# Differential-attention heads: softmax normalisation with lambda folded into the inverse sums, and a split hand-over of prompt and sample probabilities from VectorE through the PE transposes to the ScalarE copies

A Trainium2 kernel in raw Bass, reviewed for correctness before it was run.

## The reference

~~~python
import math
import jax
import jax.numpy as jnp
from jax import lax
import numpy as np
D_MODEL = 2048
BATCH = 1
SEQ = 256
DEPTH = 1
DEC_BATCH = 1
DEC_SEQ = 64
PAST_LEN = 512
CHUNK = 64
Q_BLOCK = 128
EPS = 1e-6
NEG_INF = -1e30
D_FF = 5632
DA_HEADS = 8
DA_HALF = 64
DA_HEAD_DIM = 2 * DA_HALF
DA_WIDTH = DA_HEADS * DA_HEAD_DIM
MLA_HEADS = 8
Q_LORA = 512
KV_LORA = 256
QK_NOPE = 128
QK_ROPE = 64
QK_HEAD = QK_NOPE + QK_ROPE
V_HEAD = 128
MLA_WIDTH = MLA_HEADS * V_HEAD
MIX_WIDTH = DA_WIDTH + MLA_WIDTH
IN_COLS = 3 * DA_WIDTH + Q_LORA + KV_LORA + QK_ROPE
ROPE_THETA = 10000.0
kernel_name = "hymba_diffattn_mla_macaron_stream"
def _rmsnorm(x, g):
    xf = x.astype(jnp.float32)
    y = xf * lax.rsqrt(jnp.mean(xf * xf, axis=-1, keepdims=True) + EPS)
    return (y * g.astype(jnp.float32)).astype(x.dtype)
def _swiglu(x, w_gate, w_up, w_down):
    return (jax.nn.silu(x @ w_gate) * (x @ w_up)) @ w_down
def _alibi_slopes(n):
    return jnp.asarray(np.array([2.0 ** (-8.0 * (i + 1) / n) for i in range(n)], np.float32))
def _rope(x, pos):
    half = x.shape[-1] // 2
    inv = ROPE_THETA ** (-jnp.arange(half, dtype=jnp.float32) / half)
    ang = pos.astype(jnp.float32)[:, None] * inv[None, :]
    cos = jnp.cos(ang)[:, None, :]
    sin = jnp.sin(ang)[:, None, :]
    xf = x.astype(jnp.float32)
    x1, x2 = xf[..., :half], xf[..., half:]
    return jnp.concatenate([x1 * cos - x2 * sin, x1 * sin + x2 * cos], axis=-1).astype(x.dtype)
def _chunk_mask(qpos, kpos):
    return (kpos[None, :] // CHUNK) <= (qpos[:, None] // CHUNK)
def _diff_attn_core(q, qpos, k, v, kpos, lam, slopes):
    mask = _chunk_mask(qpos, kpos)
    dist = jnp.abs(qpos[:, None] - kpos[None, :]).astype(jnp.float32)
    bias = -slopes[:, None, None] * dist[None]
    scale = DA_HALF ** -0.5
    def probs(qa, ka):
        s = jnp.einsum("bqhd,bkhd->bhqk", qa, ka, preferred_element_type=jnp.float32) * scale + bias
        return jax.nn.softmax(jnp.where(mask, s, NEG_INF), axis=-1)
    a = probs(q[..., :DA_HALF], k[..., :DA_HALF]) - lam * probs(q[..., DA_HALF:], k[..., DA_HALF:])
    return jnp.einsum("bhqk,bkhd->bqhd", a.astype(v.dtype), v)
def _mla_core(q, qpos, k, v, kpos):
    mask = _chunk_mask(qpos, kpos)
    s = jnp.einsum("bqhd,bkhd->bhqk", q, k, preferred_element_type=jnp.float32) * (QK_HEAD ** -0.5)
    p = jax.nn.softmax(jnp.where(mask, s, NEG_INF), axis=-1)
    return jnp.einsum("bhqk,bkhd->bqhd", p.astype(v.dtype), v)
def _attend(fn, q, qpos, blocked):
    if not blocked:
        return fn(q, qpos)
    B, T = q.shape[0], q.shape[1]
    nb = T // Q_BLOCK
    qb = jnp.moveaxis(q.reshape((B, nb, Q_BLOCK) + q.shape[2:]), 1, 0)
    pb = qpos.reshape(nb, Q_BLOCK)
    out = lax.map(lambda a: fn(a[0], a[1]), (qb, pb))
    return jnp.moveaxis(out, 0, 1).reshape((B, T) + out.shape[3:])
def _token_mix(h, qpos, past, w_in, lq1, lk1, lq2, lk2, da_subln, q_norm, w_uq,
               kv_norm, w_ukv, w_out, layer_idx, blocked):
    B, T, _ = h.shape
    z = h @ w_in
    o1, o2, o3 = DA_WIDTH, 2 * DA_WIDTH, 3 * DA_WIDTH
    o4, o5 = o3 + Q_LORA, o3 + Q_LORA + KV_LORA
    da_q = z[..., :o1].reshape(B, T, DA_HEADS, DA_HEAD_DIM)
    da_k = z[..., o1:o2].reshape(B, T, DA_HEADS, DA_HEAD_DIM)
    da_v = z[..., o2:o3].reshape(B, T, DA_HEADS, DA_HEAD_DIM)
    c_q = z[..., o3:o4]
    c_kv = _rmsnorm(z[..., o4:o5], kv_norm)
    k_r = _rope(z[..., o5:][:, :, None, :], qpos)[:, :, 0, :]
    q_m = (_rmsnorm(c_q, q_norm) @ w_uq).reshape(B, T, MLA_HEADS, QK_HEAD)
    q_m = jnp.concatenate([q_m[..., :QK_NOPE], _rope(q_m[..., QK_NOPE:], qpos)], axis=-1)
    if past is None:
        k_all, v_all, ckv_all, kr_all = da_k, da_v, c_kv, k_r
        kpos = qpos
    else:
        ck, cv, cckv, ckr = past
        k_all = jnp.concatenate([ck, da_k], axis=1)
        v_all = jnp.concatenate([cv, da_v], axis=1)
        ckv_all = jnp.concatenate([cckv, c_kv], axis=1)
        kr_all = jnp.concatenate([ckr, k_r], axis=1)
        kpos = jnp.arange(ck.shape[1] + T, dtype=jnp.int32)
    Tk = k_all.shape[1]
    lam_init = 0.8 - 0.6 * math.exp(-0.3 * layer_idx)
    lam = (jnp.exp(jnp.sum(lq1.astype(jnp.float32) * lk1.astype(jnp.float32)))
           - jnp.exp(jnp.sum(lq2.astype(jnp.float32) * lk2.astype(jnp.float32))) + lam_init)
    slopes = _alibi_slopes(DA_HEADS)
    out_da = _attend(lambda qb, pb: _diff_attn_core(qb, pb, k_all, v_all, kpos, lam, slopes),
                     da_q, qpos, blocked)
    out_da = _rmsnorm(out_da, da_subln) * (1.0 - lam_init)
    kv = (ckv_all @ w_ukv).reshape(B, Tk, MLA_HEADS, QK_NOPE + V_HEAD)
    k_m = jnp.concatenate(
        [kv[..., :QK_NOPE], jnp.broadcast_to(kr_all[:, :, None, :], (B, Tk, MLA_HEADS, QK_ROPE))], axis=-1)
    v_m = kv[..., QK_NOPE:]
    out_mla = _attend(lambda qb, pb: _mla_core(qb, pb, k_m, v_m, kpos), q_m, qpos, blocked)
    merged = jnp.concatenate([out_da.reshape(B, T, DA_WIDTH), out_mla.reshape(B, T, MLA_WIDTH)], axis=-1)
    return merged @ w_out, (da_k, da_v, c_kv, k_r)
def _trunk(x, qpos, caches, w, blocked):
    (ffn1_norm, ffn1_w_gate, ffn1_w_up, ffn1_w_down, mix_norm, w_in,
     lq1, lk1, lq2, lk2, da_subln, q_norm, w_uq, kv_norm, w_ukv, w_out,
     ffn2_norm, ffn2_w_gate, ffn2_w_up, ffn2_w_down, final_norm) = w
    states = []
    for l in range(DEPTH):
        x = x + 0.5 * _swiglu(_rmsnorm(x, ffn1_norm[l]), ffn1_w_gate[l], ffn1_w_up[l], ffn1_w_down[l])
        past = None if caches is None else (caches[0][l], caches[1][l], caches[2][l], caches[3][l])
        y, st = _token_mix(_rmsnorm(x, mix_norm[l]), qpos, past, w_in[l], lq1[l], lk1[l], lq2[l], lk2[l],
                           da_subln[l], q_norm[l], w_uq[l], kv_norm[l], w_ukv[l], w_out[l], l, blocked)
        x = x + y
        x = x + 0.5 * _swiglu(_rmsnorm(x, ffn2_norm[l]), ffn2_w_gate[l], ffn2_w_up[l], ffn2_w_down[l])
        states.append(st)
    y = _rmsnorm(x, final_norm)
    new_state = tuple(jnp.stack([s[i] for s in states], axis=0) for i in range(4))
    return y, new_state
def setup_inputs(seed: int = 0) -> dict:
    key = jax.random.key(seed)
    ks = jax.random.split(key, 32)
    f32 = jnp.float32
    L = DEPTH
    def nrm(k, shape, scale=1.0):
        return jax.random.normal(k, shape, f32) * scale
    def gain(k, n):
        return 1.0 + 0.05 * nrm(k, (L, n))
    return {
        "x_prompt": nrm(ks[0], (BATCH, SEQ, D_MODEL)),
        "x_sample": nrm(ks[1], (DEC_BATCH, DEC_SEQ, D_MODEL)),
        "cache_da_k": nrm(ks[2], (L, DEC_BATCH, PAST_LEN, DA_HEADS, DA_HEAD_DIM)),
        "cache_da_v": nrm(ks[3], (L, DEC_BATCH, PAST_LEN, DA_HEADS, DA_HEAD_DIM)),
        "cache_mla_ckv": nrm(ks[4], (L, DEC_BATCH, PAST_LEN, KV_LORA)),
        "cache_mla_krope": nrm(ks[5], (L, DEC_BATCH, PAST_LEN, QK_ROPE)),
        "ffn1_norm": gain(ks[6], D_MODEL),
        "ffn1_w_gate": nrm(ks[7], (L, D_MODEL, D_FF), D_MODEL ** -0.5),
        "ffn1_w_up": nrm(ks[8], (L, D_MODEL, D_FF), D_MODEL ** -0.5),
        "ffn1_w_down": nrm(ks[9], (L, D_FF, D_MODEL), D_FF ** -0.5),
        "mix_norm": gain(ks[10], D_MODEL),
        "w_in": nrm(ks[11], (L, D_MODEL, IN_COLS), D_MODEL ** -0.5),
        "da_lambda_q1": nrm(ks[12], (L, DA_HALF), 0.1),
        "da_lambda_k1": nrm(ks[13], (L, DA_HALF), 0.1),
        "da_lambda_q2": nrm(ks[14], (L, DA_HALF), 0.1),
        "da_lambda_k2": nrm(ks[15], (L, DA_HALF), 0.1),
        "da_subln": gain(ks[16], DA_HEAD_DIM),
        "mla_q_norm": gain(ks[17], Q_LORA),
        "mla_w_uq": nrm(ks[18], (L, Q_LORA, MLA_HEADS * QK_HEAD), Q_LORA ** -0.5),
        "mla_kv_norm": gain(ks[19], KV_LORA),
        "mla_w_ukv": nrm(ks[20], (L, KV_LORA, MLA_HEADS * (QK_NOPE + V_HEAD)), KV_LORA ** -0.5),
        "w_out": nrm(ks[21], (L, MIX_WIDTH, D_MODEL), MIX_WIDTH ** -0.5),
        "ffn2_norm": gain(ks[22], D_MODEL),
        "ffn2_w_gate": nrm(ks[23], (L, D_MODEL, D_FF), D_MODEL ** -0.5),
        "ffn2_w_up": nrm(ks[24], (L, D_MODEL, D_FF), D_MODEL ** -0.5),
        "ffn2_w_down": nrm(ks[25], (L, D_FF, D_MODEL), D_FF ** -0.5),
        "final_norm": 1.0 + 0.05 * nrm(ks[26], (D_MODEL,)),
    }
def reference(x_prompt, x_sample, cache_da_k, cache_da_v, cache_mla_ckv, cache_mla_krope,
              ffn1_norm, ffn1_w_gate, ffn1_w_up, ffn1_w_down, mix_norm, w_in,
              da_lambda_q1, da_lambda_k1, da_lambda_q2, da_lambda_k2, da_subln,
              mla_q_norm, mla_w_uq, mla_kv_norm, mla_w_ukv, w_out,
              ffn2_norm, ffn2_w_gate, ffn2_w_up, ffn2_w_down, final_norm):
    w = (ffn1_norm, ffn1_w_gate, ffn1_w_up, ffn1_w_down, mix_norm, w_in,
         da_lambda_q1, da_lambda_k1, da_lambda_q2, da_lambda_k2, da_subln,
         mla_q_norm, mla_w_uq, mla_kv_norm, mla_w_ukv, w_out,
         ffn2_norm, ffn2_w_gate, ffn2_w_up, ffn2_w_down, final_norm)
    pos_p = jnp.arange(x_prompt.shape[1], dtype=jnp.int32)
    y_prompt, st_p = _trunk(x_prompt, pos_p, None, w, True)
    past_len = cache_da_k.shape[2]
    pos_s = past_len + jnp.arange(x_sample.shape[1], dtype=jnp.int32)
    y_sample, st_s = _trunk(x_sample, pos_s,
                            (cache_da_k, cache_da_v, cache_mla_ckv, cache_mla_krope), w, False)
    new_da_k_p, new_da_v_p, new_ckv_p, new_kr_p = st_p
    new_da_k_s, new_da_v_s, new_ckv_s, new_kr_s = st_s
    return (y_prompt, y_sample, new_da_k_p, new_da_v_p, new_ckv_p, new_kr_p,
            new_da_k_s, new_da_v_s, new_ckv_s, new_kr_s)
_drawn_inputs = setup_inputs
def setup_inputs(seed=0):
    import zlib
    import numpy as np
    out = dict(_drawn_inputs(seed))
    spreads = {}
    factors = {'cache_mla_krope': 2.711, 'da_lambda_q2': 8.0, 'mla_q_norm': 8.0, 'ffn2_norm': 3.25}
    for name, (base, spread) in spreads.items():
        noise = np.random.default_rng([zlib.crc32(name.encode()), seed]).standard_normal(out[name].shape)
        drawn = base * np.exp(spread * noise) if base else spread * noise
        out[name] = jnp.asarray(drawn.astype(out[name].dtype))
    for name, factor in factors.items():
        out[name] = (out[name] * factor).astype(out[name].dtype)
    return out
~~~

## The kernel before

This version passed the check below.

Parts that the change does not touch are left out, as marked.

~~~python
from contextlib import ExitStack
import numpy as np
import concourse.bass as bass
from concourse import mybir
F32 = mybir.dt.float32
F32R = mybir.dt.float32r
ALU = mybir.AluOpType
ACT = mybir.ActivationFunctionType
AX_X = mybir.AxisListType.X
P = 128
D = 2048
KT = D // P
SEQ = 256
DEC = 64
T = SEQ + DEC
PAST = 512
CHUNK = 64
KEYS = PAST + DEC
F = 5632
UC = 512
UK = 4
PARTS = F // UC
HEADS = 8
DH = 128
HALF = 64
QL = 512
KVL = 256
ROPE = 64
QKH = DH + ROPE
ROPE_THETA = 10000.0
EPS = 1e-6
LAM_INIT = 0.2
JOB_CC, JOB_CTOK, JOB_KV = 20, 23, 26
DA_SCALE = HALF ** -0.5
MLA_SCALE = QKH ** -0.5
NEG = -1e30
BIG = 1e30
SLOPES = [2.0 ** (-8.0 * (i + 1) / HEADS) for i in range(HEADS)]
HB = 4
RAW_SLOTS = 4
SPLIT_SLOTS = 2
TOK = [(0, P), (P, P), (SEQ, DEC)]
NTOK = T + PAST
Y_JOBS = [(j, t, r0, rows) for j in range(4) for t, (r0, rows) in enumerate(TOK)]
C_ID, C_STACK, C_SWAP = 0, 128, 192
C_COS, C_SIN, C_DIST, C_DISTS, C_ALL = 320, 640, 960, 1344, 1920
G_F1, G_MIX, G_F2, G_FIN, G_SUB, G_Q, G_KV, G_ALL = 0, 16, 32, 48, 64, 65, 69, 71
FFN_UNITS, FFN_GROUPS = 12 * PARTS, 6 * PARTS
U_Z = FFN_UNITS
U_OA = U_Z + 32
U_UQ = U_OA + 4
U_OA2 = U_UQ + 3
U_UKV = (U_OA2 + 2, U_OA2 + 4)
U_OA3 = (U_OA2 + 3, U_OA2 + 5)
U_OB = U_OA2 + 6
U_F2 = U_OB + 8
U_END = U_F2 + FFN_UNITS
GR_Z = FFN_GROUPS
GR_OA = GR_Z + 8
GR_UQ = GR_OA + 2
GR_ROPE = GR_UQ + 3
GR_OA2 = GR_ROPE + 1
GR_OA3 = GR_OA2 + 1
GR_OB = GR_OA3 + 1
GR_F2 = GR_OB + 8
H_STEPS = PARTS - 1 + 4
Z_COLS = [0, 1024, 2048, 512, 1536, 2560, 3072, 3584]
Z_WIDTH = [UC] * 7 + [KVL + ROPE]
Z_TILE = [3, 0, 1, 2]
W_ALL = 15488
X_TOK, S_ROWS, S_LROWS = 0, 11904, 12032
F_GS, F_H, F_SQ, F_ACC, F_V, F_T = 6144, 7424, 8704, 9984, 11264, 11584
# ... lines 73 to 75 left out
M_QN, M_QR, M_KN, M_WUV, M_VM, M_KR, M_P, M_AT = 0, 2560, 3840, 5120, 7168, 10752, 11584, 12992
M_CQ, M_CKV, M_KRAW, M_SQ, M_V, M_Y, M_T, M_CTOK = 0, 3840, 4480, 4800, 6080, 6400, 6720, 11584
M_QABS, M_QRD = 14400, 14976
M_SQ2, M_CCT, M_CCKV, M_CKR, M_RT = 7168, 8704, 9728, 12608, 13120
M_WUKT, M_OLAT = M_P, M_AT + 768
M_CNEW, M_CTNEW = 8192, 8320
JOB_HB = 9
J_UKT, J_K, J_QABS, J_V = (0, 1), (2, 3, 5, 6), 4, (7, 8)
PW, DPW = 1344, 1408
PH = SEQ + P
SEGS = [(0, SEQ), (PH, SEQ), (SEQ, P), (PH + SEQ, P), (2 * PH, KEYS)]
KV_COLS = [(0, 0, KVL + ROPE), (KVL + ROPE, KVL, ROPE)]
Y_TOK = 0
Y_FIRST = 8
def build(nc, x_prompt, x_sample, cache_k, cache_v, cache_ckv, cache_kr,
# ... lines 91 to 96 left out
    with ctx:
        def sb(name, shape, dt):
            return ctx.enter_context(nc.sbuf_tensor(name, shape, dt))
        def sem(name):
            return ctx.enter_context(nc.semaphore(name))
# ... lines 102 to 114 left out
        lamin = sb("lamin", [HALF, 6], F32)
        lam = sb("lam", [P, 10], F32)
        tok = sb("tok", [P, 12], F32)
        xs = sb("xs", [P, 12], F32)
        stat = sb("stat", [P, 2, 20], F32)
        ps = ctx.enter_context(nc.psum_tensor("ps", [P, 8, 512], F32))
        ident = tab[:, C_ID:C_ID + P]
        id_in = sem("id_in")
        tab_in = sem("tab_in")
# ... lines 124 to 143 left out
        x_turned = sem("x_turned")
        x_copied = sem("x_copied")
        x_hi = sem("x_hi")
        x_lo = sem("x_lo")
        x_sums = sem("x_sums")
        x_mean = sem("x_mean")
        x_root = sem("x_root")
        x_spread = sem("x_spread")
        x_rstd = sem("x_rstd")
        mov_hi_done = sem("mov_hi_done")
        mov_lo_done = sem("mov_lo_done")
        squared = sem("squared")
        sq_added = sem("sq_added")
        norm_folded = sem("norm_folded")
        sum_ready = sem("sum_ready")
        mean_ready = sem("mean_ready")
        root_ready = sem("root_ready")
        rstd_ready = sem("rstd_ready")
        silu_done = sem("silu_done")
        gate_scaled = sem("gate_scaled")
        up_tile = sem("up_tile")
        h_tile = sem("h_tile")
        h_hi_done = sem("h_hi_done")
        h_lo_done = sem("h_lo_done")
        job_ready = sem("job_ready")
        job_drained = sem("job_drained")
        qd_zero = sem("qd_zero")
        qd_set = sem("qd_set")
        scores_ready = sem("scores_ready")
        biased = sem("biased")
        max_ready = sem("max_ready")
        exp_done = sem("exp_done")
        rows_ready = sem("rows_ready")
        at_ready = sem("at_ready")
        at_copied = sem("at_copied")
        fill_ready = sem("fill_ready")
        fill_drained = sem("fill_drained")
        pad_zero = sem("pad_zero")
        olat_ready = sem("olat_ready")
        olat_copied = sem("olat_copied")
        o_ready = sem("o_ready")
        o_split = sem("o_split")
        o_copied = sem("o_copied")
        o_hi_done = sem("o_hi_done")
        o_lo_done = sem("o_lo_done")
        lam_sq = sem("lam_sq")
        lam_sum = sem("lam_sum")
        lam_exp = sem("lam_exp")
        lam_ready = sem("lam_ready")
        n_sq = sem("n_sq")
        n_folded = sem("n_folded")
        n_sum = sem("n_sum")
        n_mean = sem("n_mean")
        n_root = sem("n_root")
        n_out = sem("n_out")
        n_hi = sem("n_hi")
        n_lo = sem("n_lo")
        swap_ready = sem("swap_ready")
        roped = sem("roped")
        c_ready = sem("c_ready")
        k_stored = sem("k_stored")
        v_stored = sem("v_stored")
        ctok_stored = sem("ctok_stored")
        y_stored = sem("y_stored")
        down_tile = sem("down_tile")
        y_tile = sem("y_tile")
        sq_tile = sem("sq_tile")
# ... lines 211 to 284 left out
        def score_seg(at, width, b=0):
            if at >= 768:
                return ps[:, b + 2:b + 4, :].rearrange("p a b -> p (a b)")[:, at - 768:at - 768 + width]
            return ps[:, b + at // PH, at % PH:at % PH + width]
        def block_of(w, r0, c0, width=UC):
            return w[0, bass.ds(r0, UK * P), bass.ds(c0, width)].rearrange("(k p) c -> p k c", p=P)
# ... lines 291 to 389 left out
        def _(pool):
# ... lines 391 to 398 left out
            def add_squares(e):
                for q in range(1, 4):
# ... lines 401 to 403 left out
                    pool.tensor_tensor(wk(F_ACC, 4 * T), wk(F_ACC, 4 * T), wk(F_SQ, 4 * T),
                                       ALU.add).then_inc(sq_added, 1)
            def scale_gate(f, i):
                pool.wait_ge(silu_done, PARTS * f + 1 + i)
                pool.tensor_tensor(wk3(F_GS, 4, T), wk3(F_GS, 4, T), R4, ALU.mult).then_inc(gate_scaled, 1)
            def store_tokens(at, width, col, dst_prompt, dst_sample, stored):
                for t, (r0, rows) in enumerate(TOK):
                    dst = (dst_prompt[r0:r0 + rows, col:col + width] if t < 2
# ... lines 412 to 450 left out
        def _(act):
# ... lines 452 to 462 left out
            def next_hi(s, i=0):
                if s + 1 < U_END:
                    hi(s + 1, i, KV_COLS if U_Z + 28 <= s + 1 < U_Z + 32 else None)
            def moving_hi(e, q, col):
                for j in range(4 * q, 4 * q + 4):
                    last = act.activation(mov_hi[:, j, :], xT[:, j, :], ACT.Copy, scale=gains[:, col + j:col + j + 1])
# ... lines 469 to 623 left out
            def z_steps(z):
                for j in range(4):
# ... lines 626 to 631 left out
                    if z == 1 and j == 2:
                        act.wait_ge(lam_sum, 1)
                        act.activation(lam[:, 0:2], ps[:, 0, 0:2], ACT.Exp).then_inc(lam_exp, 1)
                    if z in (2, 5):
                        job_steps(z // 3, j)
# ... lines 637 to 641 left out
            def exps(c, src, p, scale):
                act.wait_ge(max_ready, c + 1)
                st = stat[:, c % 2, :]
                for k, (a, w) in enumerate(SEGS):
                    last = act.activation(wk(p + a, w), src(a, w), ACT.Exp, bias=st[:, 5 + k:6 + k],
                                          scale=scale, accum_out=st[:, 10 + k:11 + k])
                last.then_inc(exp_done, 1)
            def norm_root(k, v, y, n):
                act.wait_ge(n_mean, k)
                act.activation(wk(y, n), wk(v, n), ACT.Sqrt).then_inc(n_root, 1)
            def da_exps(h):
                p = p_at(h)
                exps(h, lambda a, w: wk(p + a, w), p, 1.0)
            def job_steps(hf, j):
                if j == 1:
                    for t, (r0, rows) in enumerate(TOK):
                        n = 10 * hf + t
                        drain_job(n, wk(D_KTOK + UC * t, UC, slice(0, rows)), ps[0:rows, job_bank(n), :])
                if j == 2:
                    for hh in range(HB):
                        n = 10 * hf + 3 + hh
                        drain_job(n, wk(D_CKT + PAST * hh, PAST), ps[:, job_bank(n), :])
                    act.wait_ge(qd_zero, hf + 1)
                    act.wait_ge(drained, GR_Z + 3 * hf + 1)
                    for half in range(2):
                        d = slice(HALF * half, HALF * half + HALF)
                        last = act.copy(wk3(D_QD, 4, P, d)[:, :, DEC * half:DEC * half + DEC],
                                        wk3(D_QT, 4, T, d)[:, :, SEQ:T])
                    last.then_inc(qd_set, 1)
                if j == 3:
                    da_exps(HB * hf)
            for hf in range(2):
                for z in range(3 * hf, 3 * hf + 3):
                    z_steps(z)
                if hf == 1:
                    act.wait_ge(v_stored, 16 * 3)
                for t, (r0, rows) in enumerate(TOK):
                    n = 10 * hf + 7 + t
                    drain_job(n, wk(D_VTOK + UC * t, UC), ps[:, job_bank(n), :])
                def da_copy(h):
                    act.wait_ge(at_ready, h + 1)
                    b = 4 * hf
                    act.copy(wk(D_AT, 384), ps[:, b, 0:384])
                    act.copy(wk(D_AT + 384, 512), ps[:, b + 1, :])
                    act.copy(wk(D_AT + 896, P), ps[:, b, 384:512]).then_inc(at_copied, 1)
                h0 = HB * hf
                da_copy(h0)
                da_exps(h0 + 1)
                da_exps(h0 + 2)
                da_copy(h0 + 1)
                da_exps(h0 + 3)
                da_copy(h0 + 2)
                next_hi(U_Z + 4 * (3 * hf + 3))
                da_copy(h0 + 3)
                act.wait_ge(o_copied, h0 + HB)
                act.activation(wk(D_KT, 4 * T), wk(D_QT, 4 * T), ACT.Square).then_inc(n_sq, 1)
            def o_hi(hf, at):
                act.wait_ge(n_out, hf + 1)
                act.wait_ge(unit_used, U_Z + 28 + hf + 1)
                act.copy(mov_hi[:, 4 * hf:4 * hf + 4, :].rearrange("p a b -> p (a b)"),
                         wk(at, 4 * T)).then_inc(o_hi_done, 1)
            def latent_steps(j):
                if j == 1:
                    o_hi(0, D_O0)
                if j == 2:
                    act.wait_ge(drained, GR_Z + 7)
                    act.activation(wk(M_SQ, 4 * T), wk(M_CQ, 4 * T), ACT.Square).then_inc(n_sq, 1)
                    o_hi(1, D_O1)
                if j == 3:
                    drain_job(JOB_CC, wk(M_KR + T, PAST), ps[:, job_bank(JOB_CC), :])
                    norm_root(3, M_V, M_Y, T)
            z_steps(6)
            z_steps(7)
            next_hi(U_OA)
            act.wait_ge(drained, GR_Z + 8)
            act.activation(wk(M_SQ2, 2 * T), wk(M_CKV, 2 * T), ACT.Square).then_inc(n_sq, 1)
            next_hi(U_OA + 1)
# ... lines 719 to 743 left out
            def mla_exps(c):
                act.wait_ge(at_ready, c)
                exps(c, lambda a, w: score_seg(a, w, pair_half((c - HEADS) // 2)), M_P, MLA_SCALE)
            def mla_copy(c):
                act.wait_ge(at_ready, c + 1)
                b = turned_half(c)
                act.copy(wk3(M_AT, 2, 384), ps[:, b:b + 2, 0:384])
# ... lines 751 to 812 left out
        def _(dve):
# ... lines 814 to 829 left out
            def next_lo(s, i=0):
                if s + 1 < U_END:
                    lo(s + 1, i, KV_COLS if U_Z + 28 <= s + 1 < U_Z + 32 else None)
            def moving_lo(e, q, col):
                dve.wait_ge(mov_hi_done, 4 * (e - 1) + q + 1)
                for j in range(4 * q, 4 * q + 4):
                    last = dve.scalar_tensor_tensor(mov_lo[:, j, :], xT[:, j, :], gains[:, col + j:col + j + 1],
                                                    mov_hi[:, j, :].bitcast(F32), ALU.mult, ALU.subtract)
                last.then_inc(mov_lo_done, 1)
# ... lines 839 to 843 left out
            def norm_mean(e, bank):
                dve.wait_ge(sq_added, 3 * (e - 1) + 3)
                link(dve.tensor_tensor(wk(F_ACC, 2 * T), wk(F_ACC, 2 * T), wk(F_ACC + 2 * T, 2 * T), ALU.add))
                dve.tensor_tensor(wk(F_ACC, T), wk(F_ACC, T), wk(F_ACC + T, T), ALU.add).then_inc(norm_folded, 1)
                dve.wait_ge(sum_ready, e)
                dve.tensor_scalar(wk(F_V, T), ps[:, bank, 0:T], 1.0 / D, EPS, ALU.mult, ALU.add).then_inc(mean_ready, 1)
            def norm_rest(e):
                dve.wait_ge(root_ready, e)
                link(dve.reciprocal(wk(F_T, T), wk(F_T, T)))
                y, a = newton(F_V, F_T, F_SQ, T)
                dve.scalar_tensor_tensor(rstd[:, :], a, 1.5, y, ALU.add, ALU.mult).then_inc(rstd_ready, 1)
                dve.wait_ge(rstd_ready, e)
            def ffn(f, u0, g0):
# ... lines 857 to 872 left out
                def drain_down(s, i, g, q):
                    dve.wait_ge(unit_used, s + 1 + 12 * i)
                    dve.scalar_tensor_tensor(xT[:, 4 * q:4 * q + 4, :], bank4(g), 0.5, xT[:, 4 * q:4 * q + 4, :],
                                             ALU.mult, ALU.add).then_inc(drained, 1)
                for j in range(8):
                    if f == 0 and j == 0:
# ... lines 879 to 956 left out
            def tail_steps(s, g):
                def drain_last(m):
# ... lines 959 to 962 left out
                    dve.scalar_tensor_tensor(xT[:, 12 + m, :], bank4(g)[:, m, :], 0.5, xT[:, 12 + m, :],
                                             ALU.mult, ALU.add).then_inc(y_tile, 1)
                drain_last(0)
                drain_last(1)
# ... lines 967 to 1000 left out
            def x_norm():
                dve.wait_ge(x_sums, 3)
                dve.tensor_scalar(xs[:, 0:3], xs[:, 0:3], 1.0 / D, EPS, ALU.mult, ALU.add).then_inc(x_mean, 1)
                dve.wait_ge(x_root, 1)
                y, a, v = xs[:, 3:6], xs[:, 6:9], xs[:, 0:3]
                link(dve.reciprocal(y, y))
                link(dve.tensor_tensor(a, y, y, ALU.mult))
                link(dve.tensor_tensor(a, a, v, ALU.mult))
                link(dve.tensor_scalar(a, a, -0.5, 1.5, ALU.mult, ALU.add))
                link(dve.tensor_tensor(a, a, y, ALU.mult))
                dve.wait_ge(ones_set, 1)
# ... lines 1012 to 1060 left out
            def inverse_sums(c):
                dve.wait_ge(exp_done, c + 1)
                st = stat[:, c % 2, :]
                link(dve.reciprocal(st[:, 15:20], st[:, 10:15]))
                return st
            def maxes(c, prompt, sample, scale):
                st = stat[:, c % 2, :]
                dve.tensor_reduce(st[:, 0:2], prompt[:, :, 0:SEQ], AX_X, ALU.max)
                dve.tensor_reduce(st[:, 2:4], prompt[:, :, SEQ:PH], AX_X, ALU.max)
                link(dve.tensor_reduce(st[:, 4:5], sample, AX_X, ALU.max))
                dve.tensor_scalar(st[:, 5:10], st[:, 0:5], -scale, None, ALU.mult).then_inc(max_ready, 1)
            def bias_and_max(h):
                if h == 0:
# ... lines 1074 to 1077 left out
                if h >= 2:
                    dve.wait_ge(at_ready, h - 2 if h % HB == HB - 1 else h - 1)
                if h % HB != 2:
                    dve.memset(wk(p + PW, P - DEC), 0.0)
                dve.scalar_tensor_tensor(wk3(p, 2, PH), over(tab[:, C_DIST:C_DIST + PH], 2), -SLOPES[h],
                                         ps[:, b:b + 2, 0:PH], ALU.mult, ALU.add)
                dve.scalar_tensor_tensor(wk(p + 768, PAST), tab[:, C_DISTS:C_DISTS + PAST], -SLOPES[h],
                                         ps[:, b + 2, :], ALU.mult, ALU.add)
                dve.scalar_tensor_tensor(wk(p + 768 + PAST, DEC), tab[:, C_DISTS + PAST:C_DISTS + KEYS], -SLOPES[h],
                                         ps[:, b, PH:PH + DEC], ALU.mult, ALU.add).then_inc(biased, 1)
                dve.wait_ge(biased, h + 1)
                st = stat[:, h % 2, :]
                pairs = wk3(p, 2, PH)
                dve.tensor_reduce(st[:, 5:7], pairs[:, :, 0:SEQ], AX_X, ALU.max, negate=True)
                dve.tensor_reduce(st[:, 7:9], pairs[:, :, SEQ:PH], AX_X, ALU.max, negate=True)
                dve.tensor_reduce(st[:, 9:10], wk(p + 2 * PH, KEYS), AX_X, ALU.max, negate=True).then_inc(max_ready, 1)
            def da_norm(hf, j):
                if j == 1:
                    dve.wait_ge(n_sum, hf + 1)
                    dve.tensor_scalar(wk3(D_CKT, 4, T), ps[:, 4 * hf:4 * hf + 4, 0:T], 1.0 / DH, EPS, ALU.mult,
                                      ALU.add).then_inc(n_mean, 1)
                if j in (2, 3):
                    dve.wait_ge(n_root, hf + 1)
                    y = wk(D_CV + 2 * T * (j - 2), 2 * T)
                    link(dve.reciprocal(y, y))
                if j == 4:
                    newton(D_CKT, D_CV, D_KT, 4 * T)
                if j == 5:
                    y, a = wk(D_CV, 4 * T), wk(D_KT, 4 * T)
                    link(dve.scalar_tensor_tensor(y, a, 1.5, y, ALU.add, ALU.mult))
                    dve.scalar_tensor_tensor(wk(D_O1 if hf else D_O0, 4 * T), wk(D_QT, 4 * T),
                                             gains[:, G_SUB:G_SUB + 1], y, ALU.mult, ALU.mult).then_inc(n_out, 1)
            for hf in range(2):
                z_steps(3 * hf)
                if hf == 0:
                    z_drain(0, D_QT)
                    dve.tensor_tensor(lamin[:, 4:6], lamin[:, 0:2], lamin[:, 2:4], ALU.mult).then_inc(lam_sq, 1)
                    dve.tensor_scalar(gains[:, G_SUB:G_SUB + 1], gains[:, G_SUB:G_SUB + 1], 1.0 - LAM_INIT, None,
                                      ALU.mult)
                    link(dve.memset(lam[:, 5:10], 1.0))
                z_steps(3 * hf + 1, D_QT)
                z_drain(3 * hf + 1, D_KT)
                if hf == 0:
                    dve.wait_ge(lam_exp, 1)
                    link(dve.scalar_tensor_tensor(lam[:, 6:7], lam[:, 1:2], LAM_INIT, lam[:, 0:1],
                                                  ALU.subtract, ALU.subtract))
                    dve.tensor_copy(lam[:, 8:9], lam[:, 6:7])
                    link(dve.tensor_copy(lam[64:128, 9:10], lam[64:128, 6:7]))
                z_steps(3 * hf + 2)
                z_drain(3 * hf + 2, D_VT)
                def da_combine(h):
                    st = inverse_sums(h)
                    p = p_at(h)
                    rows = ((0, SEQ, 15), (SEQ, P, 17))
                    for at, w, k in rows:
                        ins = dve.tensor_scalar(wk(p + PH + at, w), wk(p + PH + at, w), st[:, k + 1:k + 2],
                                                lam[:, k - 9:k - 8], ALU.mult, ALU.mult)
                    link(ins)
                    for at, w, k in rows:
                        dve.scalar_tensor_tensor(wk(p + at, w), wk(p + at, w), st[:, k:k + 1],
                                                 wk(p + PH + at, w), ALU.mult, ALU.add)
                    dve.tensor_scalar(wk(p + 768, KEYS), wk(p + 768, KEYS), st[:, 19:20], lam[:, 9:10],
                                      ALU.mult, ALU.mult).then_inc(rows_ready, 1)
                def copy_o(h):
                    dve.wait_ge(o_ready, h + 1)
                    at, o = D_QT + T * (h % HB), ps[:, 4 * hf + 2 + h % 2, :]
                    dve.tensor_copy(wk(at + SEQ, DEC), o[:, SEQ:SEQ + DEC]).then_inc(o_split, 1)
                    dve.tensor_copy(wk(at, SEQ), o[:, 0:SEQ])
                    dve.wait_ge(o_split, h + 1)
                    dve.tensor_tensor(wk(at + SEQ, DEC), wk(at + SEQ, DEC), o[:, SEQ + DEC:SEQ + 2 * DEC],
                                      ALU.add).then_inc(o_copied, 1)
                h0 = HB * hf
                da_combine(h0)
                bias_and_max(h0 + 1)
                bias_and_max(h0 + 2)
                da_combine(h0 + 1)
                bias_and_max(h0 + 3)
                da_combine(h0 + 2)
                copy_o(h0)
                da_combine(h0 + 3)
                copy_o(h0 + 1)
                next_lo(U_Z + 4 * (3 * hf + 3))
                copy_o(h0 + 2)
                copy_o(h0 + 3)
            def o_lo(hf, at):
                dve.wait_ge(o_hi_done, hf + 1)
                sl = slice(4 * hf, 4 * hf + 4)
                dve.tensor_tensor(mov_lo[:, sl, :].rearrange("p a b -> p (a b)"), wk(at, 4 * T),
                                  mov_hi[:, sl, :].rearrange("p a b -> p (a b)").bitcast(F32),
                                  ALU.subtract).then_inc(o_lo_done, 1)
            def latent_fold(k, at, tiles):
                dve.wait_ge(n_sq, k)
                if tiles == 4:
                    link(dve.tensor_tensor(wk(at, 2 * T), wk(at, 2 * T), wk(at + 2 * T, 2 * T), ALU.add))
                dve.tensor_tensor(wk(at, T), wk(at, T), wk(at + T, T), ALU.add).then_inc(n_folded, 1)
            def latent_mean(k, bank, tiles):
                dve.wait_ge(n_sum, k)
                dve.tensor_scalar(wk(M_V, T), ps[:, bank, 0:T], 1.0 / (P * tiles), EPS, ALU.mult,
                                  ALU.add).then_inc(n_mean, 1)
            def latent_root(k):
                dve.wait_ge(n_root, k)
                link(dve.reciprocal(wk(M_Y, T), wk(M_Y, T)))
                y, a = newton(M_V, M_Y, M_T, T)
                link(dve.scalar_tensor_tensor(y, a, 1.5, y, ALU.add, ALU.mult))
            def latent_scale(at, tiles, col):
                y = wk(M_Y, T)
                for j in range(tiles):
                    last = dve.scalar_tensor_tensor(wk(at + T * j, T), wk(at + T * j, T),
                                                    gains[:, col + j:col + j + 1], y, ALU.mult, ALU.mult)
                last.then_inc(n_out, 1)
            def latent_steps(j):
# ... lines 1189 to 1193 left out
            def drain_out(s, g, c):
                dve.wait_ge(unit_used, s + 1)
                dve.tensor_tensor(xT[:, 4 * c:4 * c + 4, :], bank4(g), xT[:, 4 * c:4 * c + 4, :],
                                  ALU.add).then_inc(drained, 1)
            z_steps(6)
            z_steps(7, M_CQ)
# ... lines 1200 to 1207 left out
            link(dve.tensor_tensor(wk(M_RT + T, T), ps[:, 6, 0:T], sin, ALU.mult))
            dve.tensor_tensor(wk(M_KR, T), wk(M_RT, T), wk(M_RT + T, T), ALU.add).then_inc(roped, 1)
            latent_mean(4, 7, 2)
            next_lo(U_OA + 1)
# ... lines 1212 to 1231 left out
            dve.wait_ge(drained, GR_ROPE + 1)
            link(dve.tensor_tensor(wk(M_QR, 4 * T), wk(M_QR, 4 * T), wk(M_RT, 4 * T), ALU.add))
            for half in range(2):
                d = slice(ROPE * half, ROPE * half + ROPE)
# ... lines 1236 to 1244 left out
            def mask_and_max(c):
                dve.wait_ge(scores_ready, c + 1)
                b = pair_half((c - HEADS) // 2)
                for end in (SEQ, PH):
                    hidden = ps[0:64, b:b + 2, end - 64:end]
                    ins = dve.tensor_scalar(hidden, hidden, NEG, None, ALU.add)
                link(ins)
                maxes(c, ps[:, b:b + 2, 0:PH], score_seg(2 * PH, KEYS, b), MLA_SCALE)
            def mla_scale(c):
                st = inverse_sums(c)
                dve.wait_ge(at_ready, c)
                for k, (a, w) in enumerate(SEGS):
                    ins = dve.tensor_scalar(wk(M_P + a, w), wk(M_P + a, w), st[:, 15 + k:16 + k], None, ALU.mult)
                ins.then_inc(rows_ready, 1)
            def drain_fill(k):
                dve.wait_ge(fill_ready, k + 1)
                x = xT[:, 12 + k % 4, :]
                dve.tensor_tensor(x, ps[:, fill_bank(k), 0:T], x, ALU.add).then_inc(
                    fill_drained if k < 7 else drained, 1)
            def mla_o_lo(c):
# ... lines 1265 to 1291 left out
            dve.wait_ge(tok_sum, 1)
            dve.tensor_scalar(tok[:, 0:3], ps[:, 3, 0:3 * P:P], 1.0 / D, EPS, ALU.mult, ALU.add).then_inc(tok_mean, 1)
            dve.wait_ge(tok_mean, 1)
            dve.wait_ge(tok_root, 1)
# ... lines 1296 to 1298 left out
            link(dve.scalar_tensor_tensor(a, a, -0.5, v, ALU.mult, ALU.mult))
            dve.scalar_tensor_tensor(a, a, 1.5, y, ALU.add, ALU.mult).then_inc(tok_rstd, 1)
            dve.wait_ge(tok_rstd, 1)
            for n, (j, t, r0, rows) in enumerate(Y_JOBS):
# ... lines 1303 to 1307 left out
        def _(pe):
# ... lines 1309 to 1398 left out
            def turn_tile(j, t):
                r0 = TOK[t][0]
                return pe.transpose(ps[:, x_bank(j), r0:r0 + P], wk(X_TOK + t * D + P * j, P), ident)
            pe.wait_ge(ones_set, 1)
            for _ in range(12):
# ... lines 1404 to 1429 left out
            def z_unit(z, q):
# ... lines 1431 to 1457 left out
                if z == 7 and q == 2:
                    pe.wait_ge(drained, GR_Z + 7)
                    pe.wait_ge(cc_in, 16 * 3)
                    for kt in range(4):
                        ins = pe.transpose(ps[:, job_bank(JOB_CC), P * kt:P * kt + P], wk(M_CKR + P * kt, P), ident)
                    ins.then_inc(job_ready, 1)
            def z_group(z, q0=0):
# ... lines 1465 to 1469 left out
            for hf in range(2):
                z_group(3 * hf, 1 if hf else 0)
                z_group(3 * hf + 1)
                def turn_tokens(n0, at):
                    for t, (r0, rows) in enumerate(TOK):
# ... lines 1475 to 1477 left out
                        for hh in range(HB):
                            ins = pe.transpose(ps[0:rows, job_bank(n0 + t), P * hh:P * hh + P],
                                               wk(at + T * hh + r0, rows), ident)
                        ins.then_inc(job_ready, 1)
                def turn_cache(hh):
                    n = 10 * hf + 3 + hh
                    if hh:
                        pe.wait_ge(job_drained, n - 3)
                    for kt in range(4):
                        ins = pe.transpose(ps[:, job_bank(n), P * kt:P * kt + P], wk(D_CST + UC * kt + P * hh, P), ident)
                    ins.then_inc(job_ready, 1)
                def da_scores(h):
                    if h > HB * hf:
                        pe.wait_ge(biased, h)
                    hh, b = h % HB, scores_half(hf)
                    qd = wk(D_QD + P * hh, P)
                    pe.matmul(ps[:, b + 2, :], qd, wk(D_CKT + PAST * hh, PAST), start=True, stop=True)
                    pe.matmul(ps[:, b, PH:PH + DEC], qd, wk(D_KT + T * hh + SEQ, DEC), start=True, stop=True)
                    for at, rows, keys in ((0, slice(P, SEQ), SEQ), (SEQ, slice(0, P), P)):
                        for half in range(2):
                            d = slice(HALF * half, HALF * half + HALF)
                            q, k = wk(D_QT + T * hh, T, d), wk(D_KT + T * hh, T, d)
                            ins = pe.matmul(ps[:, b + half, at:at + keys], q[:, rows], k[:, 0:keys],
                                            start=True, stop=True)
                    ins.then_inc(scores_ready, 1)
                z_unit(3 * hf + 2, 0)
                pe.wait_ge(drained, GR_Z + 3 * hf + 2)
                turn_tokens(10 * hf, D_KT)
                z_unit(3 * hf + 2, 1)
                pe.wait_ge(ck_in, 16 * (hf + 1))
                for hh in range(HB):
                    turn_cache(hh)
                z_unit(3 * hf + 2, 2)
                pe.wait_ge(job_drained, 10 * hf + 7)
                pe.wait_ge(qd_set, hf + 1)
                da_scores(HB * hf)
                z_unit(3 * hf + 2, 3)
                def da_transpose(h):
                    pe.wait_ge(rows_ready, h + 1)
                    p = p_at(h)
                    for col, at in ((0, SEQ), (P, 0), (SEQ, P)):
                        pe.transpose(ps[:, 4 * hf, col:col + P], wk(p + at, P), ident)
                    for kt in range(4):
                        pe.transpose(ps[:, 4 * hf + 1, P * kt:P * kt + P], wk(p + 768 + P * kt, P), ident)
                    pe.transpose(ps[:, 4 * hf, 384:512], wk(p + 768 + PAST, P), ident).then_inc(at_ready, 1)
                def da_values(h):
                    pe.wait_ge(at_copied, h + 1)
                    if h == HB * hf:
                        pe.wait_ge(job_drained, 10 * hf + 10)
                        pe.wait_ge(cv_in, 16 * (hf + 1))
                    if h >= 2:
                        pe.wait_ge(o_copied, h - 1)
                    out = ps[:, 4 * hf + 2 + h % 2, :]
                    hd = P * (h % HB)
                    pe.matmul(out[:, 0:SEQ], wk(D_VTOK + hd, P), wk(D_AT, SEQ), start=True, stop=False)
                    pe.matmul(out[:, P:SEQ], wk(D_VTOK + UC + hd, P), wk(D_AT + SEQ, P), start=False, stop=True)
                    for kt in range(4):
                        pe.matmul(out[:, SEQ:SEQ + P], wk(D_CV + UC * kt + hd, P), wk(D_AT + 384 + P * kt, P),
                                  start=(kt == 0), stop=False)
                    pe.matmul(out[:, SEQ:SEQ + P], wk(D_VTOK + 2 * UC + hd, P), wk(D_AT + 896, P),
                              start=False, stop=True).then_inc(o_ready, 1)
                h0 = HB * hf
                da_scores(h0 + 1)
                pe.wait_ge(drained, GR_Z + 3 * hf + 3)
                turn_tokens(10 * hf + 7, D_VT)
                da_transpose(h0)
                z_tile(3 * hf + 3, 0, 0, 2)
                da_scores(h0 + 2)
                da_values(h0)
                da_scores(h0 + 3)
                z_tile(3 * hf + 3, 0, 2, 5)
                da_transpose(h0 + 1)
                z_tile(3 * hf + 3, 0, 5, 8)
                da_values(h0 + 1)
                z_tile(3 * hf + 3, 0, 8, 10)
# ... lines 1553 to 1571 left out
            for a in range(2):
                for kt in range(4):
                    ins = pe.transpose(ps[:, job_bank(JOB_CC + 1 + a), P * kt:P * kt + P],
                                       wk(M_CCKV + KVL * kt + P * a, P), ident)
                ins.then_inc(job_ready, 1)
            out_unit(U_OA + 1, GR_OA, 1, first=False)
# ... lines 1578 to 1583 left out
            for t, (r0, rows) in enumerate(TOK):
                b = job_bank(JOB_CTOK + t)
                for a in range(2):
                    pe.transpose(ps[0:rows, b, P * a:P * a + P], wk(M_CKV + T * a + r0, rows), ident)
                pe.matmul(ps[0:rows, b, KVL:KVL + ROPE], wk(M_KR + r0, rows), tab[:, C_ID:C_ID + ROPE],
                          start=True, stop=True).then_inc(job_ready, 1)
# ... lines 1590 to 1636 left out
            def mla_transpose(c):
                pe.wait_ge(rows_ready, c + 1)
                b = turned_half(c)
                for half in range(2):
                    for col, at in ((0, PH * half + SEQ), (P, PH * half), (SEQ, PH * half + P)):
                        pe.transpose(ps[:, b + half, col:col + P], wk(M_P + at, P), ident)
                for kt in range(4):
                    pe.transpose(ps[:, b + 2, P * kt:P * kt + P], wk(M_P + 768 + P * kt, P), ident)
                pe.transpose(ps[:, b, 384:512], wk(M_P + 768 + PAST, P), ident).then_inc(at_ready, 1)
            def mla_values(c):
                pe.wait_ge(at_copied, c + 1)
# ... lines 1648 to 1812 left out
_INS = ["x_prompt", "x_sample", "cache_da_k", "cache_da_v", "cache_mla_ckv", "cache_mla_krope",
# ... lines 1814 to 1817 left out
_OUTS = [(1, SEQ, D), (1, DEC, D),
         (1, 1, SEQ, HEADS, DH), (1, 1, SEQ, HEADS, DH), (1, 1, SEQ, KVL), (1, 1, SEQ, ROPE),
         (1, 1, DEC, HEADS, DH), (1, 1, DEC, HEADS, DH), (1, 1, DEC, KVL), (1, 1, DEC, ROPE)]
def kernel(**inputs):
# ... lines 1822 to 1826 left out
    args = [nc.dram_tensor(name, a.shape, F32, kind="ExternalInput").ap() for name, a in arrays.items()]
    args += [nc.dram_tensor(f"out_{i}", shape, F32, kind="ExternalOutput").ap() for i, shape in enumerate(_OUTS)]
# ... lines 1829 to 1832 left out
~~~

## The change

The change shortens the per-head chain from normalised probabilities to the value matmuls. `da_combine` multiplies the five inverse sums by the signed lambda row once. Each probability segment then needs only one per-row scalar, and the prompt rows are finished before the sample rows. Two new semaphores, `prompt_ready` and `prompt_turned`, let the PE transpose the prompt blocks while VectorE still scales the sample keys, and let ScalarE copy the turned prompt blocks out of PSUM while the PE turns the sample blocks.

~~~diff
--- before.py
+++ after.py
@@ -173,8 +173,10 @@
         biased = sem("biased")
         max_ready = sem("max_ready")
         exp_done = sem("exp_done")
         rows_ready = sem("rows_ready")
+        prompt_ready = sem("prompt_ready")
+        prompt_turned = sem("prompt_turned")
         at_ready = sem("at_ready")
         at_copied = sem("at_copied")
         fill_ready = sem("fill_ready")
         fill_drained = sem("fill_drained")
@@ -678,11 +680,12 @@
                 for t, (r0, rows) in enumerate(TOK):
                     n = 10 * hf + 7 + t
                     drain_job(n, wk(D_VTOK + UC * t, UC), ps[:, job_bank(n), :])
                 def da_copy(h):
-                    act.wait_ge(at_ready, h + 1)
+                    act.wait_ge(prompt_turned, h + 1)
                     b = 4 * hf
                     act.copy(wk(D_AT, 384), ps[:, b, 0:384])
+                    act.wait_ge(at_ready, h + 1)
                     act.copy(wk(D_AT + 384, 512), ps[:, b + 1, :])
                     act.copy(wk(D_AT + 896, P), ps[:, b, 384:512]).then_inc(at_copied, 1)
                 h0 = HB * hf
                 da_copy(h0)
@@ -1126,19 +1129,20 @@
                 z_steps(3 * hf + 2)
                 z_drain(3 * hf + 2, D_VT)
                 def da_combine(h):
                     st = inverse_sums(h)
+                    link(dve.tensor_tensor(st[:, 15:20], st[:, 15:20], lam[:, 5:10], ALU.mult))
                     p = p_at(h)
                     rows = ((0, SEQ, 15), (SEQ, P, 17))
                     for at, w, k in rows:
-                        ins = dve.tensor_scalar(wk(p + PH + at, w), wk(p + PH + at, w), st[:, k + 1:k + 2],
-                                                lam[:, k - 9:k - 8], ALU.mult, ALU.mult)
+                        ins = dve.tensor_scalar(wk(p + at, w), wk(p + at, w), st[:, k:k + 1], None, ALU.mult)
                     link(ins)
                     for at, w, k in rows:
-                        dve.scalar_tensor_tensor(wk(p + at, w), wk(p + at, w), st[:, k:k + 1],
-                                                 wk(p + PH + at, w), ALU.mult, ALU.add)
-                    dve.tensor_scalar(wk(p + 768, KEYS), wk(p + 768, KEYS), st[:, 19:20], lam[:, 9:10],
-                                      ALU.mult, ALU.mult).then_inc(rows_ready, 1)
+                        ins = dve.scalar_tensor_tensor(wk(p + at, w), wk(p + PH + at, w), st[:, k + 1:k + 2],
+                                                       wk(p + at, w), ALU.mult, ALU.add)
+                    ins.then_inc(prompt_ready, 1)
+                    dve.tensor_scalar(wk(p + 768, KEYS), wk(p + 768, KEYS), st[:, 19:20], None,
+                                      ALU.mult).then_inc(rows_ready, 1)
                 def copy_o(h):
                     dve.wait_ge(o_ready, h + 1)
                     at, o = D_QT + T * (h % HB), ps[:, 4 * hf + 2 + h % 2, :]
                     dve.tensor_copy(wk(at + SEQ, DEC), o[:, SEQ:SEQ + DEC]).then_inc(o_split, 1)
@@ -1512,12 +1516,14 @@
                 pe.wait_ge(qd_set, hf + 1)
                 da_scores(HB * hf)
                 z_unit(3 * hf + 2, 3)
                 def da_transpose(h):
-                    pe.wait_ge(rows_ready, h + 1)
+                    pe.wait_ge(prompt_ready, h + 1)
                     p = p_at(h)
                     for col, at in ((0, SEQ), (P, 0), (SEQ, P)):
-                        pe.transpose(ps[:, 4 * hf, col:col + P], wk(p + at, P), ident)
+                        ins = pe.transpose(ps[:, 4 * hf, col:col + P], wk(p + at, P), ident)
+                    ins.then_inc(prompt_turned, 1)
+                    pe.wait_ge(rows_ready, h + 1)
                     for kt in range(4):
                         pe.transpose(ps[:, 4 * hf + 1, P * kt:P * kt + P], wk(p + 768 + P * kt, P), ident)
                     pe.transpose(ps[:, 4 * hf, 384:512], wk(p + 768 + PAST, P), ident).then_inc(at_ready, 1)
                 def da_values(h):
~~~

## The check

The check is the build for the chip, then a run in the instruction-level simulator with its race detector on. The run must end, and the outputs must be finite and agree with the reference within bounds. The ways it can end:

A. it passes
B. a data race: two accesses to the same memory (SBUF, PSUM or DRAM) that nothing orders, a PSUM bank conflict among them
C. a semaphore race: a wait that different increments can meet, or an increment or clear that is not ordered with a wait and can change what the wait sees
D. deadlock or hang: instructions wait on each other for ever, whether the build finds the cycle, the simulator stops, or the run times out
E. NaN or inf turns up in an output or on the way
F. wrong values: finite, but they differ from the reference by more than the check allows
G. a read of memory that was never written or still holds another tile's data, or an access out of bounds
H. the build refuses the kernel: no space, an operand or instruction that the hardware rules do not allow, or a check of the builder such as low-precision accumulation
I. the chip stops the program with an error

## The review, before the run

**PSUM bank `4*hf` (highest risk).** This bank now has two hand-overs.
- The PE writes columns 0:384 with the three prompt transposes and signals `ins.then_inc(prompt_turned, 1)`.
- It then waits for `rows_ready`, writes bank `4*hf + 1` four times, and returns to the first bank with `pe.transpose(ps[:, 4 * hf, 384:512], wk(p + 768 + PAST, P), ident)`.
- ScalarE, released by `act.wait_ge(prompt_turned, h + 1)`, reads the same bank with `act.copy(wk(D_AT, 384), ps[:, b, 0:384])`, where `b = 4 * hf`.

What orders that copy against the last transpose? The PE's only wait in between is `pe.wait_ge(rows_ready, h + 1)`, which VectorE signals without any knowledge of that copy. ScalarE's `at_ready` wait comes after the copy. For this head, `at_copied` is waited on only in `da_values(h)`, after the transpose. So no path orders them in either direction.

The columns are disjoint (0:384 against 384:512), but both accesses span all 128 partitions of one 2 KiB bank. The Trainium skill's PSUM page says that two engines in one bank and quadrant at once collide even at disjoint columns. In the old version `at_ready` covered all eight transposes before any copy, so this overlap could not occur.

Timing gives no protection. Four transposes stand between, but for `h0 + 1` and later ScalarE may reach `da_copy` late, after `da_exps`. This is the place that deserves the least trust.

**Bank `4*hf + 1`.** The second copy waits for `at_ready`, which follows all of its writes. Safe.

**Reuse of both banks by the next head.** `da_values(h)` waits `at_copied >= h + 1` before `da_transpose(h + 1)` in the visible order. Safe.

**D_AT.** The earlier copy overwrites columns 0:384, which `da_values(h-1)` read. That work precedes `da_transpose(h)` on the PE, so `prompt_turned` follows it just as `at_ready` did. Safe where the order is visible; two of the four heads of each half are in omitted lines.

**Probabilities.** The prompt transposes read `p+256`, `p+0` and `p+128`, 128 columns each, all below 384. The remaining VectorE write covers `p+768` to `p+1343`, so it is disjoint from them. `prompt_ready` sits on the second `scalar_tensor_tensor`. The first relies on in-order completion on VectorE, as the old code did for `rows_ready`. The zero pad at `p+1344` is written in `bias_and_max` and read only after `rows_ready`. Reuse of `p` still waits for `at_ready`.

**Same-engine hazards on VectorE.** The reciprocal, the lambda product and the first scaling pass are each linked before their readers. `lam[:, 5:10]` comes from a linked memset and later copies closed by a link. Columns 5 and 7, newly read, hold 1.0.

**Counts.** Each head gives one `prompt_ready`, one `prompt_turned`, one `rows_ready` and one `at_ready`. The waits in `da_copy` and `da_transpose` are at `h + 1` for h = 0..7. The MLA waits on `rows_ready` and `at_ready` keep their offsets. Each new semaphore has one incrementing engine.

**Deadlock.** VectorE posts `prompt_ready` and then `rows_ready` with nothing foreign between them. ScalarE's first wait is met earlier than its old one. No cycle is added.

**Numerics.** `lam[:, 5:10]` is `[1, -lam, 1, -lam, 1 or -lam by row half]`. The product gives 1/s1 and -lam/s2 in the right slots: 15/16 for the 256-key rows, 17/18 for the 128-key rows, 19 for the sample. The result is `p1/s1 - lam*p2/s2`, as before up to rounding.

**Build.** The operand forms already occur elsewhere in the kernel, shapes match, and two more semaphores are unlikely to exhaust the supply.

The remaining doubt is whether the detector judges PSUM by bank or only by bytes. The visible code otherwise gives each bank to one engine at a time.

Chances: A 19%, B 75%, C 1%, D 1%, E 1%, F 1%, G 1%, H 1%, I 0%.

Forecast: B

## The result

The version failed with a data race.

~~~text
PsumBankConflict: PSUM bank conflict (core 0): Activation READ(ps) and the earlier PE WRITE(ps) both use PSUM bank 0, partitions 0-31, and nothing orders them: the earlier instruction is PE instruction #7046 and engine Activation is only synchronized with PE instructions through #7041. Two engines may not access one 2048-byte PSUM bank within the same 32-partition quadrant at the same time, reads included and whether or not their bytes overlap (here partitions 0-127 on PE and 0-127 on Activation): the bank is one single-ported RAM per partition and the hardware does not arbitrate. On trn2 the NEFF runs to completion and NRT reports TRAINIUM_NC_ERROR_TYPE_PSUM_COLLISION (NRT_EXEC_COMPLETED_WITH_ERR, code 1004), a colliding read can return corrupted data and a colliding Activation or DVE write is mostly dropped; measured for every pairing of a PE write, an Activation read or write and a DVE read or write in one block, clean across quadrants and across banks. Order the two with a semaphore wait, or put them on different banks. (neuron-cc's scheduler fences such pairs, in a pass concourse does not run; Tile serializes the accesses to each PSUM bank.)
Prior Instruction I-4536 :  PE Matmult out=[dt.float32@ps_set+384:[[4096, 128], [1, 128]]] in=[dt.float32@tab_set:[[1920, 128], [1, 128]], dt.float32@work_set+9472:[[15488, 128], [1, 128]]] start_tensor_calc=True stop_tensor_calc=True is_transpose=True tile_size=(128, 128) tile_position=(0, 0)  update:S[at_ready]++1
Current Instruction I-826 : ACT TensorCopy wait:S[prompt_turned]>=1 out=[dt.float32@work_set+11008:[[15488, 128], [1, 384]]] in=[dt.float32@ps_set:[[4096, 128], [1, 384]]] 
  Fil
~~~

## The repair

A later version passed the same check. Against the failing version:

~~~diff
--- before.py
+++ after.py
@@ -169,19 +169,18 @@
         job_drained = sem("job_drained")
         qd_zero = sem("qd_zero")
         qd_set = sem("qd_set")
         scores_ready = sem("scores_ready")
         biased = sem("biased")
         max_ready = sem("max_ready")
         exp_done = sem("exp_done")
         rows_ready = sem("rows_ready")
         prompt_ready = sem("prompt_ready")
-        prompt_turned = sem("prompt_turned")
         at_ready = sem("at_ready")
         at_copied = sem("at_copied")
         fill_ready = sem("fill_ready")
         fill_drained = sem("fill_drained")
         pad_zero = sem("pad_zero")
         olat_ready = sem("olat_ready")
         olat_copied = sem("olat_copied")
         o_ready = sem("o_ready")
         o_split = sem("o_split")
@@ -675,22 +674,21 @@
             for hf in range(2):
                 for z in range(3 * hf, 3 * hf + 3):
                     z_steps(z)
                 if hf == 1:
                     act.wait_ge(v_stored, 16 * 3)
                 for t, (r0, rows) in enumerate(TOK):
                     n = 10 * hf + 7 + t
                     drain_job(n, wk(D_VTOK + UC * t, UC), ps[:, job_bank(n), :])
                 def da_copy(h):
-                    act.wait_ge(prompt_turned, h + 1)
+                    act.wait_ge(at_ready, h + 1)
                     b = 4 * hf
                     act.copy(wk(D_AT, 384), ps[:, b, 0:384])
-                    act.wait_ge(at_ready, h + 1)
                     act.copy(wk(D_AT + 384, 512), ps[:, b + 1, :])
                     act.copy(wk(D_AT + 896, P), ps[:, b, 384:512]).then_inc(at_copied, 1)
                 h0 = HB * hf
                 da_copy(h0)
                 da_exps(h0 + 1)
                 da_exps(h0 + 2)
                 da_copy(h0 + 1)
                 da_exps(h0 + 3)
                 da_copy(h0 + 2)
@@ -1514,20 +1512,19 @@
                 z_unit(3 * hf + 2, 2)
                 pe.wait_ge(job_drained, 10 * hf + 7)
                 pe.wait_ge(qd_set, hf + 1)
                 da_scores(HB * hf)
                 z_unit(3 * hf + 2, 3)
                 def da_transpose(h):
                     pe.wait_ge(prompt_ready, h + 1)
                     p = p_at(h)
                     for col, at in ((0, SEQ), (P, 0), (SEQ, P)):
-                        ins = pe.transpose(ps[:, 4 * hf, col:col + P], wk(p + at, P), ident)
-                    ins.then_inc(prompt_turned, 1)
+                        pe.transpose(ps[:, 4 * hf, col:col + P], wk(p + at, P), ident)
                     pe.wait_ge(rows_ready, h + 1)
                     for kt in range(4):
                         pe.transpose(ps[:, 4 * hf + 1, P * kt:P * kt + P], wk(p + 768 + P * kt, P), ident)
                     pe.transpose(ps[:, 4 * hf, 384:512], wk(p + 768 + PAST, P), ident).then_inc(at_ready, 1)
                 def da_values(h):
                     pe.wait_ge(at_copied, h + 1)
                     if h == HB * hf:
                         pe.wait_ge(job_drained, 10 * hf + 10)
                         pe.wait_ge(cv_in, 16 * (hf + 1))
~~~

## Which parts matter

Each of these was run through the same check:

- only the part of the repair at lines 684 to 687 (from `act.wait_ge(prompt_turned, h + 1)`) of the failing version: passed the check
- only the part of the repair at lines 1523 to 1524 (from `ins = pe.transpose(ps[:, 4 * hf, col:col + P], wk(p + at, P), ident)`) of the failing version: deadlocked ("DeadlockException: Deadlock detected! / simulate(): machine quiescent with 24 timeline(s) still parked — deadlock: /   core 0 I-1781: parked on SemWait { wait: SyncWait { sync_type: semaphore, id: 163, ant_name: Some("exp_done"), wait_mode: sem_ge_imm, wait_value: Some(2), wait_reg: None }, receive_overhead_ns: 7 }")

## Why

**The fault.** PSUM bank `4*hf` is written by the PE in two pieces. The change released ScalarE after the first piece.

In `da_transpose(h)` the three prompt transposes write columns 0:384 of that bank, and `ins.then_inc(prompt_turned, 1)` fires. The PE then waits for `rows_ready` and writes four blocks to bank `4*hf + 1`. Last, it goes back to the first bank with `pe.transpose(ps[:, 4 * hf, 384:512], wk(p + 768 + PAST, P), ident).then_inc(at_ready, 1)`.

In `da_copy(h)` ScalarE now runs `act.wait_ge(prompt_turned, h + 1)` and then `act.copy(wk(D_AT, 384), ps[:, b, 0:384])`, with `b = 4 * hf`. Its wait on `at_ready` comes only after this copy. In the other direction, the PE's wait for this head's `at_copied` stands in `da_values(h)`, after the last transpose. So the copy and the last transpose have no order between them.

**The message against the code.**
- The ScalarE instruction waits `S[prompt_turned]>=1`. Since the wait is `h + 1`, this is `h = 0`, so `hf = 0` and the bank is 0, as reported.
- The prior PE instruction writes at `ps_set+384` and carries `S[at_ready]++1`. In `da_transpose`, only the last transpose does both.
- ScalarE is synchronized through PE #7041 and the conflicting write is #7046. The gap of five fits four `kt` transposes plus the last one, which makes #7041 the third prompt transpose.

The bytes are disjoint, columns 0:384 against 384:512. The check judges by bank and 32-partition quadrant, and both accesses span partitions 0-127. The old code was ordered because `at_ready` stood before all three copies.

**What repairs it.** The runs of parts decide. The edit in `da_copy` alone passed: the first wait becomes `act.wait_ge(at_ready, h + 1)` and the later, now redundant, one goes. `at_ready` rides on the last of the eight transposes, so `da_copy(h)` touches neither bank until the PE has finished that head's transposes in both. This is a real ordering, not a silenced check.

Removing the `prompt_turned` increment is cleanup. Run alone it deadlocks, because ScalarE still waits for a signal that nobody sends. In ScalarE's code `da_copy(h0)` stands before `da_exps(h0 + 1)`, whose last activation would raise `exp_done` to 2. ScalarE therefore stops in `da_copy(0)`. The waiter in the message, for `exp_done` at 2, matches `inverse_sums(1)` at the head of `da_combine(h0 + 1)`, which comes on VectorE after `da_combine(h0)`. Deleting the semaphore's declaration is cleanup too: the passing partial run kept it.

**What is not involved.** The lambda product in `da_combine`, the single-scalar scaling and the `prompt_ready` hand-over all survive in the passing version. The PE may still begin the prompt transposes early. Only ScalarE's early start is lost.

**What is not settled.** The printed output holds one report. The other seven heads run the same code and have the same gap, but no message shows them. How far the two accesses would overlap in time is not shown either; the report states the absence of an order. Giving the prompt blocks a bank of their own would also separate the engines and keep the early copy, if a free bank exists there (not run).

## On a chip

Yes, it can go wrong where the two accesses overlap in time: the Trainium skill's PSUM page reports that a TensorE write beside a ScalarE read in one bank and quadrant raises `PSUM_COLLISION` even at disjoint columns, and that colliding reads mostly return wrong data. The damaged data would be the turned prompt probabilities in `D_AT`, which feed the value matmuls. Whether the two overlap in a given run on the chip is not shown.

## The review in hindsight

The forecast was right, and the review named the exact pair: the copy of columns 0:384 released by `prompt_turned`, and the last transpose into columns 384:512 of the same bank. Two steps decided it. It asked for an order in both directions and found this head's `at_copied` waited on "only in `da_values(h)`, after the transpose". It then judged the conflict by bank and not by bytes.

One remark was right but incomplete: "for `h0 + 1` and later ScalarE may reach `da_copy` late, after `da_exps`" names later heads only. The report came at the first head, `prompt_turned>=1`, and it states a missing order, not a measured overlap. Before `da_copy(h0)` ScalarE also has other work, the three `drain_job` calls on the V tokens, so a late arrival there could be read from the code as well.

## What to carry to other kernels

When a hand-over between engines is split so that the consumer starts earlier, list every later write of the producer and check whether any goes back to a PSUM bank the consumer now reads. Disjoint columns do not separate two engines in one bank and 32-partition quadrant; check for another bank, another quadrant, or a wait that orders the two accesses. Look for the order in both directions: here the consumer's wait on the last write came after its read, and the producer's wait on the consumer came after its write. When such a split is taken back, move the waiter together with the increment: dropping the increment alone deadlocked.
